# A change to a kernel

A Trainium2 kernel in raw Bass. Each change is traced through the code before it is run; then its result is given, and at the end why.

## The inputs

From the reference program:

~~~python
D_MODEL = 1024
BATCH = 1
SEQ = 2048
DEPTH = 1
GRID_W = 64
CTX_LEN = 256
MIX_W = D_MODEL
HEAD_DIM = 64
GDN_W = MIX_W // 2
HGRN_W = MIX_W - GDN_W
GDN_HEADS = GDN_W // HEAD_DIM
HGRN_HEADS = HGRN_W // HEAD_DIM
CONV_W = 3
CHUNK = 64
D_FF = 4 * D_MODEL
N_MOD = 6
EPS = 1e-6
LB_FLOOR = 1e-30
IN_SIZES = (3 * GDN_W, GDN_W, 4 * GDN_HEADS, HGRN_W, HGRN_W, HGRN_W, HGRN_W, HGRN_W)
N_IN = 4 * GDN_W + 4 * GDN_HEADS + 5 * HGRN_W
kernel_name = 'hybrid_gdn_hgrn2_prefix_dit'
_drawn_inputs = setup_inputs
def setup_inputs(seed: int = 0) -> dict:
    key = jax.random.key(seed)
    ks = jax.random.split(key, 20)
    nrm = lambda k, shape, s: jax.random.normal(k, shape, jnp.float32) * s
    x = nrm(ks[0], (BATCH, SEQ, D_MODEL), 1.0)
    c = nrm(ks[1], (BATCH, D_MODEL), 1.0)
    ctx = nrm(ks[2], (BATCH, CTX_LEN, D_MODEL), 1.0)
    c_ctx = nrm(ks[3], (D_MODEL,), 1.0)
    w_mod = nrm(ks[4], (DEPTH, D_MODEL, N_MOD * D_MODEL), D_MODEL ** -0.5)
    b_mod = nrm(ks[5], (DEPTH, N_MOD * D_MODEL), 0.02)
    norm1_g = 1.0 + nrm(ks[6], (DEPTH, D_MODEL), 0.05)
    norm2_g = 1.0 + nrm(ks[7], (DEPTH, D_MODEL), 0.05)
    w_in = nrm(ks[8], (DEPTH, D_MODEL, N_IN), D_MODEL ** -0.5)
    conv_w = nrm(ks[9], (DEPTH, CONV_W, 3 * GDN_W), CONV_W ** -0.5)
    a_log = jnp.log(jax.random.uniform(ks[10], (DEPTH, 2, GDN_HEADS), jnp.float32, 1.0, 16.0))
    dt_bias = jnp.log(jnp.expm1(jax.random.uniform(ks[11], (DEPTH, 2, GDN_HEADS), jnp.float32, 1e-3, 1e-1)))
    gdn_norm_g = 1.0 + nrm(ks[12], (DEPTH, HEAD_DIM), 0.05)
    hgrn_norm_g = 1.0 + nrm(ks[13], (DEPTH, HEAD_DIM), 0.05)
    lb_logits = nrm(ks[14], (DEPTH, 2, HGRN_W), 0.5)
    w_out = nrm(ks[15], (DEPTH, MIX_W, D_MODEL), MIX_W ** -0.5)
    w_mlp1 = nrm(ks[16], (DEPTH, D_MODEL, D_FF), D_MODEL ** -0.5)
    w_mlp2 = nrm(ks[17], (DEPTH, D_FF, D_MODEL), D_FF ** -0.5)
    final_g = 1.0 + nrm(ks[18], (D_MODEL,), 0.05)
    return {'x': x, 'c': c, 'ctx': ctx, 'c_ctx': c_ctx, 'w_mod': w_mod, 'b_mod': b_mod,
            'norm1_g': norm1_g, 'norm2_g': norm2_g, 'w_in': w_in, 'conv_w': conv_w,
            'a_log': a_log, 'dt_bias': dt_bias, 'gdn_norm_g': gdn_norm_g, 'hgrn_norm_g': hgrn_norm_g,
            'lb_logits': lb_logits, 'w_out': w_out, 'w_mlp1': w_mlp1, 'w_mlp2': w_mlp2, 'final_g': final_g}
def setup_inputs(seed=0):
    import zlib
    import numpy as np
    out = dict(_drawn_inputs(seed))
    spreads = {}
    factors = {'ctx': 6.992, 'c_ctx': 5.646, 'gdn_norm_g': 3.738, 'hgrn_norm_g': 4.815}
    for name, (base, spread) in spreads.items():
        noise = np.random.default_rng([zlib.crc32(name.encode()), seed]).standard_normal(out[name].shape)
        drawn = base * np.exp(spread * noise) if base else spread * noise
        out[name] = __import__('jax').numpy.asarray(drawn.astype(out[name].dtype))
    for name, factor in factors.items():
        out[name] = (out[name] * factor).astype(out[name].dtype)
    return out
~~~

## The kernel

This version passes the check below. Parts that the changes do not touch are left out, as marked.

~~~python
from contextlib import ExitStack
import numpy as np
import concourse.bass as bass
from concourse import mybir
from concourse.alu_op_type import AluOpType as ALU
F32 = mybir.dt.float32
F32R = mybir.dt.float32r
I32 = mybir.dt.int32
ACT = mybir.ActivationFunctionType
AX_X = mybir.AxisListType.X
ds = bass.ds
P = 128
D = 1024
KT = D // P
SEQ, CTX = 2048, 256
TOK = CTX + SEQ
HD = 64
HEADS = 8
# ... lines 19 to 21 left out
CH = 64
NCH = TOK // CH
CCH = CTX // CH
SPOS = CTX + SEQ + CTX
C2 = 128
NL2, NC2 = SEQ // C2, CTX // C2
FF = 4 * D
FT = FF // P
TB = 512
# ... lines 31 to 33 left out
V_BMOD, V_G1, V_G2, V_GF, V_CONV, V_LB, V_GDN, V_HGRN, V_END = 0, 48, 56, 64, 72, 108, 116, 117, 118
K_ID, K_ONE, K_BD = 0, 1, 2
K_INCL, K_EYE, K_L1T, K_LV, K_SEL, K_LAST = 3, 4, 5, 6, 16, 18
K_PAIR = 20
# ... lines 38 to 44 stand in the diff
    m = np.zeros((K_END, P, P), np.float32)
    half = r // CH == c // CH
# ... lines 47 to 52 stand in the diff
    m[K_L1T] = (u // 2 == w // 2) & np.where(back, u > w, u < w)
    for k, s in enumerate((2, 4, 8, 16, 32)):
        blk = u // (2 * s) == w // (2 * s)
        ul, wl = u // s % 2 == 0, w // s % 2 == 0
        m[K_LV + 2 * k] = blk & ul & ~wl
        m[K_LV + 2 * k + 1] = blk & ~ul & wl
    m[K_SEL] = half & (r % CH == CH - 1)
    m[K_SEL + 1] = half & (r % CH == 0)
    m[K_LAST] = r == np.where(back, P - 1, CH - 1)
    m[K_LAST + 1] = r == np.where(back, CH, 0)
    for k in range(7):
        m[K_PAIR + k] = (r >> k + 1 == c >> k + 1) & (r >> k != c >> k)
    for x in range(2):
        m[K_PICK, x * HD:(x + 1) * HD, 2 * (NW_SUM - 1) + x] = 1
        for b in range(NW_SUM):
            m[K_SPREAD + b, 2 * b + x, x * HD:(x + 1) * HD] = 1
# ... lines 69 to 75 left out
def phase_front(nc, e):
# ... lines 77 to 80 left out
    with nc.cleanup_on_exit(), ExitStack() as ctx:
        def sb(n, s, dt=F32):
            return ctx.enter_context(nc.sbuf_tensor(n, s, dt))
        def sem(n):
            return nc.alloc_semaphore(name="n_" + n)
# ... lines 86 to 110 left out
        sq_act, sq_dve, root, inv, diag_ready, bc_ready = (
            sem("sq_a"), sem("sq_d"), sem("root"), sem("inv"), sem("diag"), sem("bc"))
# ... lines 113 to 119 left out
        with nc.Block() as block:
            @block.sync
            def _(sp):
                sp.dma_start(crow[0:8, :], e.c.rearrange("o (r n) -> (o r) n", n=P)).then_inc(crow_in, 16)
                sp.dma_start(crow[8:16, :], e.c_ctx.rearrange("(r n) -> r n", n=P)).then_inc(crow_in, 16)
                sp.dma_start(e.cst[:, :, :], e.consts[:, 0:3, :]).then_inc(const_in, 16)
# ... lines 126 to 159 left out
            def _(pe):
# ... lines 161 to 176 left out
                def spread(b):
                    pe.wait_ge(diag_ready, b + 1)
                    if b >= 2:
                        pe.wait_ge(u_ready, 8 * (b - 1))
                    for a in range(BLOCKS[b][0]):
                        last = nc.tensor.matmul(mp[:, b % 2, a * P:(a + 1) * P], e.ones, diag[:, a, :], start=True, stop=True)
                    last.then_inc(bc_ready, 1)
# ... lines 184 to 200 left out
                spread(0)
                for k in range(3, KT):
                    turn(0, k)
                for b in range(1, 1 + NB):
                    turn(b, 0)
                    spread(b)
# ... lines 207 to 209 left out
            def _(act):
# ... lines 211 to 228 left out
                def square(b, a):
                    t = T0[b] + a
                    tile_in(act, b, a)
                    n = sq_counts(b - 1)[0] if b else 0
                    if n + a:
                        act.wait_ge(sq_act, n + a)
                    nc.scalar.activation(junk[:, :].rearrange("p (i t) -> p i t", t=TB), x_tile(b, a), ACT.Square,
                                         accum_out=ss[:, t:t + 1]).then_inc(sq_act, 1)
                def roots(b):
# ... lines 238 to 241 left out
                    nc.scalar.activation(rs[:, t:t + n], ss[:, t:t + n], ACT.Sqrt, bias=e.eps[:, :], scale=1.0 / D).then_inc(root, 1)
# ... lines 243 to 254 left out
                for a in range(2):
                    square(0, a)
                roots(0)
                for a in range(3):
                    square(1, a)
# ... lines 260 to 262 left out
                for b in range(1 + NB):
                    for k in range(KT + 1):
# ... lines 265 to 268 left out
                        if 1 <= b < NB and 3 <= k < 6:
                            square(b + 1, k - 3)
# ... lines 271 to 273 left out
            def _(dve):
# ... lines 275 to 282 left out
                dve.reciprocal(tmp[:, :], tmp2[:, :]).then_inc(chain, 1)
# ... lines 284 to 294 left out
                def square(b):
                    t = T0[b] + 3
                    tile_in(dve, b, 3)
                    if b > 1:
                        dve.wait_ge(mrow_act, 1)
                        dve.wait_ge(mrow_dve, 1)
                        dve.wait_ge(sq_dve, b - 1)
                    nc.vector.scalar_tensor_tensor(mp[:, 2:4, :] if b > 1 else ur[:, 0:2, :], x_tile(b, 3), 1.0, x_tile(b, 3), ALU.mult, ALU.mult,
                                                   accum_out=ss[:, t:t + 1]).then_inc(sq_dve, 1)
                def inverse(b):
                    t, n = T0[b], BLOCKS[b][0]
                    dve.wait_ge(root, b + 1)
                    dve.reciprocal(rs[:, t:t + n], rs[:, t:t + n]).then_inc(inv, 1)
                    dve.wait_ge(inv, b + 1)
                    if b:
                        dve.wait_ge(bc_ready, b)
                    for a in range(n):
                        last = dve.tensor_scalar(diag[:, a, :], e.ident, rs[:, t + a:t + a + 1], None, ALU.mult)
                    last.then_inc(diag_ready, 1)
# ... lines 314 to 333 left out
                inverse(0)
                square(1)
# ... lines 336 to 348 left out
                for b in range(1 + NB):
                    for k in range(KT + 1):
# ... lines 351 to 354 left out
                        if b == 0 and k == 2:
                            inverse(1)
                        if 1 <= b < NB and k == 4:
                            square(b + 1)
                        if 1 <= b < NB and k == 7:
                            inverse(b + 1)
# ... lines 361 to 365 left out
def phase_project(nc, e):
    with ExitStack() as ctx:
        def sb(n, s, dt=F32):
            return ctx.enter_context(nc.sbuf_tensor(n, s, dt))
        def sem(n):
            return ctx.enter_context(nc.semaphore(n))
        raw = e.p_raw
        whi = sb("p_whi", [P, 2, KT, P], F32R)
# ... lines 374 to 380 stand in the diff
        mw, macc = sb("p_mw", [P, 2, TB]), sb("p_macc", [P, TB])
        w_in = e.p_w_in
        mw_in = [sem("p_mw_in0"), sem("p_mw_in1")]
        m_part, m_acc, m_sums = sem("p_m_part"), sem("p_m_acc"), sem("p_m_sums")
# ... lines 385 to 389 left out
        act_y, sq_ready, ss_done, root_ready, inv_ready, mul_done = (
# ... lines 391 to 397 left out
        def blocks_of(has_ctx):
            out = [(0, CTX, 0, 1, None)] if has_ctx else []
            return out + [(b + 1, TB, CTX + TB * b, CTX + 2 + TB * b, b) for b in range(NB)]
        FULL = blocks_of(True)
# ... lines 402 to 407 stand in the diff
        def bank_read(m, j):
            return group_no(m, (0, 2, 3, 4, 4)[j])
        def tap(m, w):
            return e.cols[:, V_CONV + w * QKV + m:V_CONV + w * QKV + m + 1]
        class Count:
            pass
        def walk(one_kind):
            b = Count()
            b.tile, b.group, b.out, b.ready, b.acty, b.par, b.mul = 1 + QKV, 5 + 5 * QKV, 64 * QKV // 2, QKV // 2, 5 * QKV, 0, 5 * QK
# ... lines 417 to 428 left out
        def dst_of(kind, i, u):
            t = i * 2 + u
            if kind in ("ga", "gb"):
                s = e.sga if kind == "ga" else e.sgb
                return [(s[ds(t, 1), :, :], yrow[u][:, 0:SEQ])]
            if kind == "hq":
                return [(e.shq[ds(t, 1), :, :], yrow[u][:, 0:SEQ])]
            if kind == "hv":
                return [(e.shv[ds(t, 1), :, :], yrow[u][:, :])]
            d = 0 if kind == "hff" else 1
            out = []
            for s, row in ((e.shf, yrow[u]), (e.shk, srow)):
                for h in range(2):
                    out.append((s[ds(t * 2 + h, 1), d * HD:(d + 1) * HD, :], row[h * HD:(h + 1) * HD, :]))
            return out
# ... lines 444 to 449 stand in the diff
                    sp.wait_ge(w_lo, m + 2)
                    sp.dma_start(raw[:, (m + 1) % 2], win[:, :, (m + 2) * P:(m + 3) * P]).then_inc(w_in[(m + 1) % 2], 16)
                def store_ab(dst, rows, src, d):
                    dst = dst.rearrange("c h t -> h c t")
                    for q in range(4):
                        r = src[32 * q + rows:32 * q + rows + HEADS, :].rearrange("h (c t) -> h c t", t=CH)
                        n = TB // CH
# ... lines 457 to 467 left out
                def store(m):
                    y = yrow[m % 2]
                    sp.wait_ge(y_ready[m % 2], m // 2 + 1)
                    k, t = divmod(m, TILES)
                    for h in range(2):
                        d = e.skqv[t % 2 * HD:(t % 2 + 1) * HD, :, t // 2 * 2 + (1, 0, 2)[k] * PAIRS + h, :]
                        r = y[h * HD:(h + 1) * HD, :].rearrange("p (c t) -> p c t", t=CH)
# ... lines 475 to 499 left out
            def _(pe):
                def group(q, blk, m):
                    bank, n, _, _, _ = blk
                    for k in range(KT):
                        for j, (w, h) in enumerate(((whi, e.h_hi), (whi, e.h_lo), (wlo, e.h_hi))):
                            last = nc.tensor.matmul(pg[0:m, bank, 0:n], w[:, q, k, 0:m], h[bank][:, k, :],
                                                    start=(k == 0 and j == 0), stop=(k == KT - 1 and j == 2))
                    last.then_inc(group_full, 1)
                def narrow():
                    steps = [(0, lambda q: slice(CH * q, CH * q + CH), lambda q: 0), (None, lambda q: slice(0, TB), lambda q: q + 1)]
                    for first, cols_of, bank_of in steps:
                        for k in range(KT):
                            for half in (e.h_hi, e.h_lo):
                                for q in range(4):
                                    bank, c = bank_of(q), cols_of(q)
                                    last = nc.tensor.matmul(pg[32 * q:32 * q + AB_W, bank, c], raw[:, 0, k, 0:AB_W],
                                                            half[bank][:, k, c].bitcast(F32),
                                                            start=(k == 0 and half is e.h_hi), stop=(k == KT - 1 and half is e.h_lo))
                                    if first is None and k == KT - 1 and half is e.h_lo:
                                        last.then_inc(group_full, 1)
                        if first is not None:
# ... lines 521 to 533 stand in the diff
                    for s in range(TB // P):
                        last = nc.tensor.matmul(modps[:, c * 4 + s:c * 4 + s + 1], macc[:, s * P:(s + 1) * P],
                                                e.ones[:, 0:1], start=True, stop=True)
                    last.then_inc(m_sums, 1)
                for m in range(QKV):
                    pe.wait_ge(w_lo, m + 2)
# ... lines 540 to 555 stand in the diff
                    bl = blocks_of(has)
                    n = len(bl)
                    late = 1 if kind == "ga" else 0
                    with pe.Fori(0, TILES // 2) as i:
# ... lines 560 to 597 left out
            def _(act):
# ... lines 599 to 605 left out
                for j, (bank, _, _, _, lat) in enumerate(FULL):
                    act.wait_ge(group_full, j + 1)
                    for q in (range(4) if lat is None else (lat,)):
                        r = slice(32 * q, 32 * q + 32)
                        src = pg[r, bank, CH * q:CH * (q + 1)] if lat is None else pg[r, bank, :]
                        to = slice(TB, AL) if lat is None else slice(0, TB)
# ... lines 612 to 623 left out
                def begin(m, j):
                    bank, w, at, _, _ = FULL[j]
                    act.wait_ge(group_full, group_no(m, j))
                    if j == 0:
                        if m == 1:
                            act.wait_ge(ab_out, 16 * 32)
                        elif m:
                            act.wait_ge(y_out[m % 2], 64 * (m // 2))
                    nc.scalar.activation(yrow[m % 2][:, at:at + w], pg[:, bank, 0:w], ACT.Copy, scale=tap(m, 1)).then_inc(begun, 1)
                def silu(m, j):
                    _, w, at, _, _ = FULL[j]
# ... lines 635 to 682 stand in the diff
                def one_kind(kind, col, has, b):
                    bl = blocks_of(has)
                    n = len(bl)
                    with act.Fori(0, TILES // 2) as i:
                        for u in range(2):
# ... lines 688 to 692 left out
                            for j, (bank, w, at, _, lat) in enumerate(bl):
# ... lines 694 to 699 left out
                                src = pg[:, bank, 0:w]
                                base = 0 if has else CTX
                                if lat is not None and kind in ("hq", "hff", "hfb", "hv"):
                                    src = src.rearrange("p (r c) -> p r c", c=GRID_W)
                                    def put(row, back=kind == "hfb"):
                                        v = row[:, CTX - base:CTX - base + SEQ]
# ... lines 706 to 711 left out
                                last = nc.scalar.activation(put(yrow[u]), src, f)
                                if kind in ("hff", "hfb"):
                                    last = nc.scalar.activation(put(srow), src, ACT.Sigmoid, scale=-1.0)
                                last.then_inc(group_free, 1)
                            act.wait_ge(group_free, i * (2 * n) + (b.group + (u + 1) * n))
                            act.sem_inc(act_y, n)
# ... lines 718 to 721 left out
            def _(dve):
# ... lines 723 to 737 left out
                def gate_scans():
                    g, z = ab_g, ab_m
                    dve.wait_ge(ab_d, 3)
                    dve.memset(z, 1.0).then_inc(ab_d, 1)
                    dve.wait_ge(ab_d, 4)
                    dve.memset(z[:, 0:AL:CH], 0.0).then_inc(ab_d, 1)
                    dve.wait_ge(ab_d, 5)
                    dve.tensor_tensor_scan(ab_c, z, g, 0.0, ALU.mult, ALU.add).then_inc(ab_d, 1)
                    dve.wait_ge(ab_d, 6)
                    dve.memset(z[:, 0:AL:CH], 1.0).then_inc(ab_d, 1)
                    dve.memset(z[:, CH - 1:AL:CH], 0.0).then_inc(ab_d, 1)
                    dve.wait_ge(ab_d, 8)
                    dve.tensor_tensor_scan(g[:, ::-1], z[:, ::-1], g[:, ::-1], 0.0, ALU.mult, ALU.add).then_inc(ab_d, 1)
                def conv(m, j):
                    _, w, at, _, _ = FULL[j]
                    y, s = yrow[m % 2], 5 * m + j
                    c = j * TB
                    lo, hi = (1 if j < 2 else 0), (w - 1 if j in (0, 4) else w)
                    dve.wait_ge(begun, s + 1)
                    dve.scalar_tensor_tensor(y[:, at + lo:at + w], pgf[:, c + lo - 1:c + w - 1], tap(m, 0), y[:, at + lo:at + w],
                                             ALU.mult, ALU.add).then_inc(conv_a, 1)
                    dve.wait_ge(conv_a, s + 1)
                    if 1 <= j < 4:
# ... lines 761 to 800 stand in the diff
                            t = b.tile + u
                            split((t + 1) % 2, i * 2 + (t + 2))
                            tile = i * 2 + u
                            if kind in ("hff", "hfb"):
# ... lines 805 to 808 left out
                                dve.wait_ge(act_y, i * 10 + (b.acty + 5 * u + 5))
                                dve.tensor_scalar(yrow[u][:, :], yrow[u][:, :], par[:, 0:1], par[:, 1:2], ALU.mult, ALU.add).then_inc(mul_done, 1)
                                dve.tensor_scalar(srow[:, :], srow[:, :], par[:, 0:1], None, ALU.mult).then_inc(mul_done, 1)
                                dve.wait_ge(mul_done, i * 4 + (b.mul + 2 * u + 2))
                                dve.sem_inc(y_ready[u], 1)
                            if kind == "hq":
                                dve.wait_ge(act_y, i * 8 + (b.acty + 4 * u + 4))
                                dve.tensor_scalar(yrow[u][:, 0:SEQ], yrow[u][:, 0:SEQ], float(HD) ** -0.5, None, ALU.mult).then_inc(mul_done, 1)
                                dve.wait_ge(mul_done, i * 2 + (b.mul + u + 1))
# ... lines 818 to 828 left out
def context_rows(eng, e, n):
    src = {"f": e.shf, "k": e.shk, "v": e.shv}[n]
    eng.dma_start(e.c_rows[n], src[:, :, 0:CTX].rearrange("h p t -> p h t")).then_inc(e.c_in[n], 16)
def context_scans(dve, e, first, end):
    f, sc = e.c_rows["f"], e.c_s
    one = e.ones[0:HD, 0:C2 - 1], e.ones[HD:P, 0:C2 - 1]
# ... lines 835 to 838 left out
        last = dve.tensor_tensor_scan(sc[HD:P, h, a + 1:b], f[HD:P, h, a:b - 1], one[1], 1.0, ALU.mult, ALU.mult)
# ... lines 840 to 849 left out
def lane_rows(eng, e):
    lo, hi = slice(0, HD), slice(HD, P)
    for g in range(2):
        tok = g * C2
        ahead, back = CTX + tok, CTX + SEQ - C2 - tok
# ... lines 855 to 861 left out
def phase_gdn(nc, e):
    with nc.cleanup_on_exit(), ExitStack() as ctx:
        def sb(n, s, dt=F32):
            return ctx.enter_context(nc.sbuf_tensor(n, s, dt))
        def sem(n):
            return nc.alloc_semaphore(name=n)
        W = [2, PAIRS, CH]
# ... lines 869 to 872 left out
        kqa, kvb, qb = sb("g_kqa", [P, 2, 2, PAIRS, CH]), sb("g_kvb", [P, 2, 2, PAIRS, CH]), sb("g_qb", [P, *W])
# ... lines 874 to 920 left out
        def halves(h):
            return slice(h * HD, (h + 1) * HD)
# ... lines 923 to 945 left out
        with nc.Block() as block:
            @block.sync
            def _(sp):
                prime(sp, o_out)
                def load_rows(i, n):
                    for g in range(2):
                        v = e.sgam[g][ds(chunks(i, n)[g], 1)].rearrange("c (a h) t -> h c a t", h=2)
                        for h in range(2):
                            sp.dma_start(grow[h * HD:(h + 1) * HD, g:g + 1],
                                         v[h].unsqueeze(0).to_broadcast([HD, 1, PAIRS, CH])).then_inc(grow_in, 16)
# ... lines 956 to 1016 left out
            def _(pe):
# ... lines 1018 to 1070 left out
                def inverse(t):
                    return lambda r, g, a: t[r, a % 2, 2 * g + a // 2, :]
                def part(t, first, second):
                    def view(r, y, a):
                        at = (first, second)[a // 2] + a % 2 * CH
                        return banks(t)[r, y, at:at + CH]
# ... lines 1077 to 1130 left out
                def body(i, n, a, c, pre):
                    m = n - 1
                    def product(l):
# ... lines 1134 to 1139 left out
                        turn(turned_at(pa, l), inverse(tt))
                        to_channels(straight(pa, l), tile(nn), inverse(tt)).then_inc(tx_done, 1)
# ... lines 1142 to 1146 left out
                    def late_product(l):
# ... lines 1148 to 1150 left out
                        turn(turned_at(pc, l), inverse(tt2))
                        to_channels(straight(pc, l), tile(nn2), inverse(tt2)).then_inc(tx2_done, 1)
# ... lines 1153 to 1184 left out
                    def tz():
                        pe.wait_ge(pred2_done, at(i, m, 3, 3))
                        pe.sem_inc(go, 1)
                        across(side(pb, 1), inverse(tt2), tile(z)).then_inc(tz_done, 1)
# ... lines 1189 to 1244 left out
            def _(act):
# ... lines 1246 to 1254 left out
                def first():
                    act.dma_start(msk[:, :, :], e.consts[:, K_INCL:K_PAIR + 1, :]).then_inc(const_in, 16)
# ... lines 1257 to 1262 left out
                    for d in range(2):
                        for h in range(2):
                            n = 2 * d + h
                            at_w = slice(2 * d + 1, 2 * d + 5, 3) if h else slice(2 * d, 2 * d + 6, 5)
# ... lines 1267 to 1517 left out
def phase_hgrn_context(nc, e):
    with ExitStack() as ctx:
        def sb(n, s, dt=F32):
            return ctx.enter_context(nc.sbuf_tensor(n, s, dt))
        def sem(n):
            return ctx.enter_context(nc.semaphore(n))
# ... lines 1524 to 1568 left out
def phase_hgrn_chunks(nc, e):
    with nc.cleanup_on_exit(), ExitStack() as ctx:
        def sb(n, s, dt=F32):
            return ctx.enter_context(nc.sbuf_tensor(n, s, dt))
        def sem(n):
            return nc.alloc_semaphore(name=n)
        def lanes(n, s):
            return [sb(f"b_{n}{g}", s) for g in range(2)]
        def turns(n, s, first=None):
# ... lines 1578 to 1592 left out
        py = ctx.enter_context(nc.psum_tensor("b_py", [P, PAIRS, C2], F32))
# ... lines 1594 to 1641 left out
        with nc.Block() as block:
            @block.sync
            def _(sp):
                lo, hi = slice(0, HD), slice(HD, P)
# ... lines 1646 to 1649 left out
                def place(g, i, m):
                    if i is None:
                        tok = (2 * m + g) * C2
                        return tok, CTX + tok, SEQ - C2 - tok
                    return (i * (4 * C2) + (2 * m + g) * C2, i * (4 * C2) + (CTX + (2 * m + g) * C2),
# ... lines 1655 to 1680 left out
                def f_back(g, i, m):
                    f_free(g, i, m)
                    sp.dma_start(fb[g][m % 2][hi], heads(e.shf, hi, place(g, i, m)[2] + CTX)).then_inc(f_in[g][m % 2], 16)
# ... lines 1684 to 1698 left out
                def k_back(g, i, m):
                    k_free(g, i, m)
                    sp.dma_start(ks[g][m % 2][hi], heads(e.shk, hi, place(g, i, m)[2] + CTX)).then_inc(k_in[g][m % 2], 16)
# ... lines 1702 to 1704 left out
                def first():
                    for x in range(2):
                        r = slice(x * HD, x * HD + HD)
                        sp.dma_start(msk[r], e.consts[r, K_PAIR:K_PAIR + NA, r]).then_inc(const_in, 16)
# ... lines 1709 to 1772 left out
            def _(pe):
                lo, hi = slice(0, HD), slice(HD, P)
# ... lines 1775 to 1829 left out
                def sums(g, i, m):
                    p = m % 2
                    pe.wait_ge(a_up[g], at(i, m, NA, NA))
                    pe.wait_ge(vt_ready[g], at(i, m, 1, 1))
                    pe.wait_ge(kt_ready[g], at(i, m, 1, 1))
                    pe.sem_inc(go, 1)
                    pz = px[:, :, :, :].rearrange("p x h d -> p x (h d)")
                    def values(t, cross):
                        for a in range(PAIRS):
                            for x in range(2):
                                k = slice(x * HD, x * HD + HD)
                                q = 1 - x if cross else x
                                for y in (lo, hi):
                                    last = nc.tensor.matmul(pz[y, q, a * HD:a * HD + HD], vt[g][p][k, a, y], t[k, 2 * a + (y == hi), :],
                                                            start=(a == 0 and not cross), stop=(a == PAIRS - 1 and cross))
                        return last
                    values(am[g][p], False).then_inc(o_half[g], 1)
                    pe.wait_ge(o_half[g], at(i, m, 1, 1))
                    pe.wait_ge(a_last[g], at(i, m, 1, 1))
                    pe.sem_inc(go, 1)
                    values(ax[g][p], True).then_inc(o_full[g], 1)
                    tail_space(pe, g, i, m, vt_ready, d_taken)
                    pe.sem_inc(go, 1)
                    new = py[:, :, :].rearrange("p a (y d) -> p (a y) d", y=2)
                    for h in range(HEADS):
                        r = slice(h % 2 * HD, h % 2 * HD + HD)
                        for x in range(2):
                            last = nc.tensor.matmul(new[x * HD:x * HD + HD, h, :], kdt[:, h, x, :], vt[g][p][:, h // 2, r],
                                                    start=True, stop=True)
                    last.then_inc(d_full[g], 1)
# ... lines 1860 to 1870 left out
                def body(i, j, a, c, pre):
                    for l in range(L2):
# ... lines 1873 to 1880 left out
                        if c and l in (1, 3):
                            sums(l // 2, i, j - 1)
# ... lines 1883 to 1888 left out
            def _(act):
                lo, hi = slice(0, HD), slice(HD, P)
# ... lines 1891 to 2005 left out
            def _(dve):
# ... lines 2007 to 2038 left out
                def tail(g, i, m):
# ... lines 2040 to 2042 left out
                    for r, slot in ((slice(0, HD), n), (slice(HD, P), back)):
# ... lines 2044 to 2046 left out
                def head(g, i, m):
# ... lines 2048 to 2053 left out
                    lo, hi = slice(0, HD), slice(HD, P)
# ... lines 2055 to 2070 left out
def phase_hgrn_states(nc, e):
    NS = NC2 + NL2
    with ExitStack() as ctx:
        def sb(n, s, dt=F32):
            return ctx.enter_context(nc.sbuf_tensor("s_" + n, s, dt))
        def sem(n):
            return ctx.enter_context(nc.semaphore("s_" + n))
        st = sb("st", [P, 4, NL2, HD])
        o, sq = sb("o", [P, 2, SEQ]), sb("sq", [P, SEQ])
        R = 2 * NW_SUM
        rt, gs = sb("rt", [R, 2, P]), sb("gs", [P, 1 + NL2, HEADS])
        yb, gb = sb("yb", [P, 2, SEQ]), sb("gb", [P, 2, SEQ])
        ps = ctx.enter_context(nc.psum_tensor("s_ps", [P, SEQ], F32))
        pn = ctx.enter_context(nc.psum_tensor("s_pn", [R, P], F32))
        bc = ctx.enter_context(nc.psum_tensor("s_bc", [P, 3, TB], F32))
        sb("apart", [P, 6 * P + R])
        G, at = TB // CH, nc.sbuf_base
        e.y_at = at
        qd = sb("qd", [P, 2, 2, SEQ])
        pick, spread = sb("pick", [P, 2 * R - 2]), sb("spread", [R, NW_SUM, P])
# ... lines 2091 to 2095 left out
        const_in, decays, scanned, ordered, full, o_sum, squared, normed, root, inv, spread_done, done, gated, gated_last = (
            sem(n) for n in ("const", "gs", "scan", "ord", "full", "o", "sqd", "nrm", "root", "inv", "bc", "done", "gated", "gated_last"))
        with nc.Block() as block:
            @block.sync
            def _(sp):
                sp.dma_start(pick[:, :], e.consts[:, K_PICK, 0:2 * R - 2]).then_inc(const_in, 16)
                sp.dma_start(spread[:, :, :], e.consts[0:R, K_SPREAD:K_SPREAD + NW_SUM, :]).then_inc(const_in, 16)
# ... lines 2103 to 2132 left out
            def _(pe):
# ... lines 2134 to 2143 left out
                def sums(a):
                    pe.wait_ge(squared, a + 1)
                    if a:
                        pe.wait_ge(root, a)
                    for b in range(NW_SUM):
                        k = 2 * (NW_SUM - 1 - b)
                        last = nc.tensor.matmul(pn[:, :], pick[:, k:k + R], sq[:, b * P:(b + 1) * P],
                                                start=(b == 0), stop=(b == NW_SUM - 1))
                    last.then_inc(normed, 1)
                def spreads(a, some):
                    pe.wait_ge(inv, a + 1)
                    for b in some:
# ... lines 2156 to 2158 left out
                        for k in range(TB // P):
                            last = nc.tensor.matmul(bc[:, n % 3, k * P:(k + 1) * P], spread[:, b * (TB // P) + k, :], rt[:, a % 2, :],
                                                    start=True, stop=True)
                        last.then_inc(spread_done, 1)
# ... lines 2163 to 2169 left out
                sums(0)
                outputs(2)
                sums(1)
# ... lines 2173 to 2176 left out
                sums(2)
                spreads(2, range(3))
                sums(3)
# ... lines 2180 to 2182 left out
            def _(act):
# ... lines 2184 to 2189 left out
                def square(a):
                    act.wait_ge(o_sum, a + 1)
                    if a:
                        act.wait_ge(normed, a)
                    nc.scalar.activation(sq[:, :], o[:, a % 2], ACT.Square).then_inc(squared, 1)
                def roots(a):
                    act.wait_ge(normed, a + 1)
                    if a >= 2:
                        act.wait_ge(spread_done, NB * (a - 1))
                    nc.scalar.activation(rt[:, a % 2, :], pn[:, :], ACT.Sqrt, bias=e.eps[0:R, :], scale=1.0 / HD).then_inc(root, 1)
# ... lines 2200 to 2204 left out
                square(0)
# ... lines 2206 to 2208 left out
                square(1)
                order(6)
                order(7)
                for a in range(1, PAIRS):
                    if a + 1 < PAIRS:
                        roots(a)
                        square(a + 1)
# ... lines 2216 to 2218 left out
            def _(dve):
# ... lines 2220 to 2233 left out
                def inverse(a):
                    dve.wait_ge(root, a + 1)
                    dve.reciprocal(rt[:, a % 2, :], rt[:, a % 2, :]).then_inc(inv, 1)
                def scale(a):
                    cols = TB // ROWS
                    for b in range(NB):
                        n = NB * a + b
                        dve.wait_ge(spread_done, n + 1)
# ... lines 2242 to 2253 left out
                inverse(0)
                scan(3)
                inverse(1)
                for a in range(PAIRS):
# ... lines 2258 to 2260 left out
                    if 1 <= a < PAIRS - 1:
                        inverse(a + 1)
# ... lines 2263 to 2318 left out
def phase_merge(nc, e):
    G = TB // CH
    with ExitStack() as ctx:
        def sb(n, s, dt=F32):
            return ctx.enter_context(nc.sbuf_tensor(n, s, dt))
        def sem(n):
            return ctx.enter_context(nc.semaphore(n))
        of = [e.y_of, sb("y_of1", [P, G, PAIRS, HD])]
# ... lines 2327 to 2339 left out
        added, squared, summed, root, inv, scaled, turned, gated = (
            sem("y_" + n) for n in ("add", "sq", "sum", "root", "inv", "scaled", "turned", "gated"))
# ... lines 2342 to 2345 left out
        with nc.Block() as block:
# ... lines 2347 to 2392 left out
            def _(act):
# ... lines 2394 to 2396 left out
                def square(b):
                    act.wait_ge(added, b + 1)
                    if b >= 1:
                        act.wait_ge(summed, b)
                    nc.scalar.activation(sq[:, :, :, :], of[b % 2][:, :, :, :], ACT.Square).then_inc(squared, 1)
                def roots(b):
                    act.wait_ge(summed, b + 1)
                    nc.scalar.activation(ms[:, :, :], ms[:, :, :], ACT.Sqrt, bias=e.eps[:, :], scale=1.0 / HD).then_inc(root, 1)
# ... lines 2405 to 2447 left out
            def _(dve):
# ... lines 2449 to 2467 left out
                def sums(b):
                    dve.wait_ge(squared, b + 1)
                    if b >= 1:
                        dve.wait_ge(scaled, b)
                    dve.tensor_reduce(ms[:, :, :], sq[:, :, :, :], AX_X, ALU.add).then_inc(summed, 1)
                def scale(b):
                    p = b % 2
                    dve.wait_ge(root, b + 1)
                    dve.reciprocal(ms[:, :, :], ms[:, :, :]).then_inc(inv, 1)
# ... lines 2477 to 2499 left out
def phase_out(nc, e):
    FC = FF // D
    with ExitStack() as ctx:
        def sb(n, s, dt=F32):
            return ctx.enter_context(nc.sbuf_tensor("o_" + n, s, dt))
        def sem(n):
            return ctx.enter_context(nc.semaphore("o_" + n))
# ... lines 2507 to 2515 left out
        bank = ctx.enter_context(nc.psum_tensor("o_pg", [P, 4, TB], F32))
# ... lines 2517 to 2526 left out
        x_added, sq_done, root, inv, scaled = sem("x_added"), sem("sq"), sem("root"), sem("inv"), sem("scaled")
# ... lines 2528 to 2581 left out
        with nc.Block() as block:
# ... lines 2583 to 2812 left out
            def _(act):
# ... lines 2814 to 2824 left out
                def take_p1(i):
# ... lines 2826 to 2829 left out
                    nc.scalar.activation(part[:, 0], bank[:, BX, :], ACT.Copy).then_inc(p1_ready, 1)
# ... lines 2831 to 2837 left out
                def rectify(i, k, src, to):
# ... lines 2839 to 2841 left out
                    nc.scalar.activation(to, to, ACT.Square).then_inc(f_ready, 1)
                def f_unit(i, q):
                    t = f_tile(i)
                    if q == 2:
                        act.wait_ge(product, 7 * i + 3)
                        f_free(act, i)
                        nc.scalar.activation(t[:, 0, 0], quarter(bank[:, BX, :]), ACT.Relu).then_inc(c11_act, 1)
                        act.wait_ge(c11_act, i - M1 + 1)
                        nc.scalar.activation(t[:, 0, 0], t[:, 0, 0], ACT.Square).then_inc(f_ready, 1)
# ... lines 2851 to 2854 left out
                def squares(i):
# ... lines 2856 to 2859 left out
                    act.wait_ge(root, norm_no(i))
# ... lines 2861 to 2865 left out
                def roots(i):
# ... lines 2867 to 2870 left out
                    nc.scalar.activation(rs[:, :], ss[:, :], ACT.Sqrt, bias=e.eps[:, :], scale=1.0 / D).then_inc(root, 1)
# ... lines 2872 to 2932 left out
            def _(dve):
# ... lines 2934 to 2947 left out
                def combine(i, q):
                    dve.wait_ge(product, 7 * i + q + 1)
                    if q == 1:
# ... lines 2951 to 2955 left out
                        dve.tensor_tensor(place(i, "u2"), like(i, bank[:, BY, :]), like(i, part[:, 0]), ALU.add).then_inc(u2_ready, 1)
                    if q == 2 and is_x(i):
                        x_got(dve, i)
                        t = x_tile(i)[:, 0, 0:TB]
                        dve.tensor_tensor(t, bank[:, BX, :], t, ALU.add).then_inc(c11_dve, 1)
                    if q == 3:
                        dve.tensor_tensor(place(i, "u3"), like(i, bank[:, BY, :]), like(i, part[:, 0]), ALU.add).then_inc(u3_ready, 1)
                    if q == 4:
                        dve.wait_ge(u3_ready, i + 1)
                        dve.tensor_tensor(place(i, "c22"), like(i, bank[:, BV, :]), place(i, "u3"), ALU.add).then_inc(c22_ready, 1)
                    if q == 5:
                        dve.wait_ge(c22_ready, i + 1)
                        dve.tensor_tensor(place(i, "c21"), like(i, bank[:, BZ, :]), place(i, "u3"), ALU.add).then_inc(c21_ready, 1)
                    if q == 6:
                        dve.wait_ge(u2_ready, i + 1)
                        dve.tensor_tensor(place(i, "c12"), like(i, bank[:, BV, :]), place(i, "u2"), ALU.add).then_inc(c12_ready, 1)
# ... lines 2972 to 2977 left out
                def inverse(i):
                    n = i if i < M1 else NW + i - (N - NW)
                    dve.wait_ge(root, n + 1)
                    dve.reciprocal(rs[:, :], rs[:, :]).then_inc(inv, 1)
# ... lines 2982 to 3021 left out
def program(nc, a):
# ... lines 3023 to 3027 left out
    e.w_out, e.w_mlp1, e.w_mlp2, e.consts, e.out = (a[n] for n in ("w_out", "w_mlp1", "w_mlp2", "consts", "out"))
    with ExitStack() as ctx:
        def dram(n, s):
            return nc.dram_tensor("scr_" + n, s, F32, kind="Internal").ap()
        def sb(n, s, dt=F32):
            return ctx.enter_context(nc.sbuf_tensor(n, s, dt))
# ... lines 3034 to 3044 left out
        e.ident, e.ones, e.onebd = e.cst[:, K_ID, :], e.cst[:, K_ONE, :], e.cst[:, K_BD, :]
# ... lines 3046 to 3080 left out
~~~

## The check

Each version is built for the chip and then run in the instruction-level simulator with its race detector on. The run must end, and the outputs must be finite and agree with the reference within bounds. A version can fail by a data race, a semaphore race, a deadlock, NaN or inf, wrong values, a read of memory that it has not written, or a refusal by the build. The simulator fills memory that was never written with NaN and refuses most reads of bytes that still belong to an earlier tile. The race detector takes semaphore waits and drains, with what follows from them, as order. Queue order serves between TensorE's matmuls and transposes, except in the row-tile case below; on another engine it does not order a compute instruction's write after an earlier compute instruction's read, whatever the distance. It also counts as data races, when nothing orders them, two engines on one PSUM bank and 32-partition quadrant, reads included; two matmuls from different row tiles of one tiling mode into one bank and quadrant; and two Pool instructions in which different Q7 cores both read or both write the same 16 partitions, the cores being counted from each operand's start partition. A wait on an engine's compute instruction covers its earlier compute instructions. Most reads of SBUF or PSUM bytes last written under another tensor's name are refused, padding included.

## Change 1, to the kernel above

~~~diff
--- before.py
+++ after.py
@@ -38,7 +38,8 @@
 K_PICK = K_PAIR + 7
 K_SPREAD = K_PICK + 1
 NW_SUM = SEQ // P
-K_END = K_SPREAD + NW_SUM
+K_FAN = K_SPREAD + NW_SUM
+K_END = K_FAN + 1
 def constants():
     r = np.arange(P)[:, None]
     c = np.arange(P)[None, :]
@@ -47,6 +48,7 @@
     m[K_ID] = r == c
     m[K_ONE] = 1
     m[K_BD] = half
+    m[K_FAN] = (r % 32 == 0) & (c < HD) | (r % 32 == 16) & (c >= HD)
     u, w, back = r % CH, c % CH, c // CH == 1
     m[K_INCL] = np.where(back, u >= w, u <= w)
     m[K_EYE] = np.where(u == w, -1, 0)
@@ -374,7 +376,7 @@
         wlo = sb("p_wlo", [P, 2, KT, P], F32R)
         yrow = [sb("p_y%d" % u, [P, TOK]) for u in range(2)]
         srow = sb("p_s", [P, TOK])
-        rt = sb("p_rt", [P, 2, TB])
+        fan = sb("p_fan", [P, P])
         par = sb("p_par", [P, 4])
         pg = ctx.enter_context(nc.psum_tensor("p_pg", [P, 5, 512], F32))
         pn = ctx.enter_context(nc.psum_tensor("p_pn", [P, 3, 512], F32))
@@ -402,6 +404,9 @@
         QKV, QK = 3 * TILES, 2 * TILES
         pgf = pg[:, :, :].rearrange("p b t -> p (b t)")
         AL = TB + CTX // 4
+        rt = sb("p_rt", [P, AL])
+        fan_in, spread_done = sem("p_fan_in"), sem("p_spread")
+        pick = e.onebd[:, HD - 16:HD + 16]
         ab_y, ab_g, ab_m, ab_c = (yrow[1][:, x * AL:(x + 1) * AL] for x in range(4))
         def group_no(m, j):
             return 5 + 5 * m + j + 1
@@ -444,6 +449,7 @@
         with nc.Block() as block:
             @block.sync
             def _(sp):
+                sp.dma_start(fan[:, :], e.consts[:, K_FAN, :]).then_inc(fan_in, 16)
                 sp.wait_ge(group_full, 5)
                 sp.dma_start(raw[:, 0], win[:, :, P:2 * P]).then_inc(w_in[0], 16)
                 def load(m):
@@ -521,13 +527,29 @@
                             last.then_inc(group_full, 1)
                 pe.wait_ge(w_in[0], 16)
                 narrow()
-                def sums(m, j):
-                    s = 5 * m + j
-                    pe.wait_ge(sq_ready, s + 1)
-                    if s >= 3:
-                        pe.wait_ge(root_ready, s - 2)
-                    _, w, at, _, _ = FULL[j]
-                    nc.tensor.matmul(pn[:, s % 3, 0:w], e.onebd, srow[:, at:at + w], start=True, stop=True).then_inc(ss_done, 1)
+                def sums(m):
+                    pe.wait_ge(sq_ready, 5 * m + 5)
+                    if m:
+                        pe.wait_ge(mul_done, 5 * m)
+                    for q in range(4):
+                        nc.tensor.matmul(pn[32 * q:32 * q + 32, 0, :], pick, srow[:, CTX + TB * q:CTX + TB * (q + 1)], start=True, stop=True)
+                    for q in range(4):
+                        last = nc.tensor.matmul(pn[32 * q:32 * q + 32, 1, 0:CH], pick, srow[:, CH * q:CH * (q + 1)], start=True, stop=True)
+                    last.then_inc(ss_done, 1)
+                def spread(m, first):
+                    pe.wait_ge(inv_ready, m + 1)
+                    if first:
+                        pe.wait_ge(fan_in, 16)
+                        for q in range(3):
+                            r = slice(32 * q, 32 * q + 32)
+                            last = nc.tensor.matmul(pn[:, q, :], fan[r, :], rt[r, 0:TB], start=True, stop=True)
+                    else:
+                        pe.wait_ge(mul_done, 5 * m + 2)
+                        nc.tensor.matmul(pn[:, 0, :], fan[96:P, :], rt[96:P, 0:TB], start=True, stop=True)
+                        for q in range(4):
+                            r = slice(32 * q, 32 * q + 32)
+                            last = nc.tensor.matmul(pn[:, 1, CH * q:CH * (q + 1)], fan[r, :], rt[r, TB:AL], start=True, stop=True)
+                    last.then_inc(spread_done, 1)
                 def mod_sums(c, released):
                     pe.wait_ge(m_acc, c + 1)
                     pe.wait_ge(group_free, released)
@@ -540,16 +562,11 @@
                     for j, blk in enumerate(FULL):
                         pe.wait_ge(group_free, bank_read(m - 1, j) if m else j + 1)
                         group((m + 1) % 2, blk, P)
-                        if j == 0 and 1 <= m <= QK:
-                            sums(m - 1, 3)
-                        if j == 1 and 1 <= m <= QK:
-                            sums(m - 1, 4)
-                        if j == 1 and m < QK:
-                            sums(m, 0)
-                        if j == 3 and m < QK:
-                            sums(m, 1)
-                        if j == 4 and m < QK:
-                            sums(m, 2)
+                        if 1 <= m <= QK:
+                            if j == 1:
+                                sums(m - 1)
+                            if j >= 3:
+                                spread(m - 1, j == 3)
                     if m % TILES == TILES - 1:
                         mod_sums(m // TILES, group_no(m, 0))
                 def one_kind(kind, col, has, b):
@@ -635,48 +652,40 @@
                     y = yrow[m % 2][:, at:at + w]
                     act.wait_ge(group_free, group_no(m, j))
                     nc.scalar.activation(y, y, ACT.Silu).then_inc(act_y, 1)
-                    if m < QK:
-                        act.wait_ge(act_y, 5 * m + j + 1)
-                        if m:
-                            act.wait_ge(ss_done, 5 * (m - 1) + j + 1)
-                        nc.scalar.activation(srow[:, at:at + w], y, ACT.Square).then_inc(sq_ready, 1)
-                def root(m, j):
-                    s = 5 * m + j
-                    w = FULL[j][1]
-                    act.wait_ge(ss_done, s + 1)
-                    if s >= 2:
-                        act.wait_ge(mul_done, s - 1)
+                def square(m, j):
+                    _, w, at, _, _ = FULL[j]
+                    act.wait_ge(act_y, 5 * m + j + 1)
+                    if m and j == 0:
+                        act.wait_ge(ss_done, m)
+                    nc.scalar.activation(srow[:, at:at + w], yrow[m % 2][:, at:at + w], ACT.Square).then_inc(sq_ready, 1)
+                def root(m):
+                    act.wait_ge(ss_done, m + 1)
+                    if m:
+                        act.wait_ge(spread_done, 2 * m)
                     f = float(HD) if m < TILES else 1.0
-                    nc.scalar.activation(rt[:, s % 2, 0:w], pn[:, s % 3, 0:w], ACT.Sqrt,
+                    nc.scalar.activation(rt[:, :], pn[:, 0:2, :].rearrange("p b t -> p (b t)")[:, 0:AL], ACT.Sqrt,
                                          bias=(e.eps64 if m < TILES else e.eps)[:, :], scale=f).then_inc(root_ready, 1)
                 for m in range(QKV):
                     if m == 0:
                         begin(0, 0)
                         silu(0, 0)
+                        square(0, 0)
                         gate_logs()
                     split(m % 2, 16 * ((m + 2) // 2 + 1), group_no(m, 0) - 1)
                     if m:
                         begin(m, 0)
-                    if 1 <= m <= QK:
-                        root(m - 1, 3)
-                    if m:
                         silu(m, 0)
                     begin(m, 1)
                     if 1 <= m <= QK:
-                        root(m - 1, 4)
-                    if m < QK:
-                        root(m, 0)
-                    begin(m, 2)
-                    silu(m, 1)
-                    begin(m, 3)
-                    silu(m, 2)
-                    if m < QK:
-                        root(m, 1)
-                    begin(m, 4)
-                    if m < QK:
-                        root(m, 2)
-                    silu(m, 3)
-                    silu(m, 4)
+                        root(m - 1)
+                    if 1 <= m < QK:
+                        square(m, 0)
+                    for j in range(1, 5):
+                        if j < 4:
+                            begin(m, j + 1)
+                        silu(m, j)
+                        if m < QK:
+                            square(m, j)
                     if m >= QK:
                         act.wait_ge(act_y, 5 * m + 5)
                         act.sem_inc(y_ready[m % 2], 1)
@@ -761,40 +770,38 @@
                         dve.wait_ge(begun, s + 2)
                     dve.scalar_tensor_tensor(y[:, at:at + hi], pgf[:, c + 1:c + 1 + hi], tap(m, 2), y[:, at:at + hi],
                                              ALU.mult, ALU.add).then_inc(group_free, 1)
-                def norm(m, j):
+                def inverse(m):
+                    dve.wait_ge(root_ready, m + 1)
+                    dve.reciprocal(rt[:, :], rt[:, :]).then_inc(inv_ready, 1)
+                def norm(m, j, bank, wave):
                     _, w, at, _, _ = FULL[j]
-                    y, s = yrow[m % 2][:, at:at + w], 5 * m + j
-                    r = rt[:, s % 2, 0:w]
-                    dve.wait_ge(root_ready, s + 1)
-                    dve.reciprocal(r, r).then_inc(inv_ready, 1)
-                    dve.wait_ge(inv_ready, s + 1)
-                    dve.tensor_tensor(y, y, r, ALU.mult).then_inc(mul_done, 1)
+                    y = yrow[m % 2][:, at:at + w]
+                    dve.wait_ge(spread_done, 2 * m + wave)
+                    dve.tensor_tensor(y, y, pn[:, bank, 0:w], ALU.mult).then_inc(mul_done, 1)
                 for m in range(QKV):
+                    before = 1 <= m <= QK
                     if m == 0:
                         conv(0, 0)
                         gate_rows()
                     split(m % 2, m + 3)
                     if m:
                         conv(m, 0)
-                    if 1 <= m <= QK:
-                        norm(m - 1, 3)
-                        norm(m - 1, 4)
+                    if before:
+                        inverse(m - 1)
+                    conv(m, 1)
+                    if m == 0:
+                        gate_scans()
+                    conv(m, 2)
+                    if before:
+                        for q in range(3):
+                            norm(m - 1, q + 1, q, 1)
+                    conv(m, 3)
+                    if before:
+                        norm(m - 1, 4, 0, 2)
+                        norm(m - 1, 0, 1, 2)
                         dve.wait_ge(mul_done, 5 * m)
                         dve.sem_inc(y_ready[(m - 1) % 2], 1)
-                    if m == 0:
-                        conv(0, 1)
-                        gate_scans()
-                    if m < QK:
-                        norm(m, 0)
-                    if m:
-                        conv(m, 1)
-                    conv(m, 2)
-                    if m < QK:
-                        norm(m, 1)
-                    conv(m, 3)
                     conv(m, 4)
-                    if m < QK:
-                        norm(m, 2)
                 def one_kind(kind, col, has, b):
                     with dve.Fori(0, TILES // 2) as i:
                         for u in range(2):
~~~

### Trace

1. The hunks, in order.
- Constants: new plane `K_FAN`, `K_END` grows by one; `m[K_FAN]` has rows 0, 32, 64, 96 set on columns 0..63 and rows 16, 48, 80, 112 on columns 64..127.
- `rt [P,2,TB]` is replaced by `fan [P,P]`; the new `rt` is `[P,AL]`, AL = 512 + 64 = 576; new semaphores `fan_in`, `spread_done`; `pick = e.onebd[:, 48:80]`.
- SP: one DMA into `fan`, `fan_in` += 16.
- PE: `sums(m)` (eight matmuls into `pn` banks 0, 1), `spread(m, first)` (`pn` banks 0..2), called at j = 1, 3, 4 of trip m for tile m-1.
- ACT: `square` split from `silu`; `root(m)` once per tile over 576 columns of `pn`; new issue order.
- DVE: `inverse(m)`; `norm` now reads `pn`; new order; `y_ready` increment moved after `conv(m, 3)`.

2. Sizes. `TILES` is left out; 3·512 columns over P = 128 give QKV = 12, so TILES = 4, QK = 8, NB = 4. `FULL[0]` has w = 256, at = 0; `FULL[j]` has w = 512, at = 256 + 512(j-1). SBUF per partition: `rt` falls from 4096 to 2304 bytes, `fan` adds 512, a net drop. `pn` keeps three banks.

3. Values. `pick` is [128, 32]: columns 0..15 are `onebd` columns 48..63 (ones on rows 0..63), columns 16..31 are columns 64..79 (ones on rows 64..127). In quadrant q, partitions 32q..32q+15 hold head 0's sum of squares and 32q+16..32q+31 head 1's, for latent block q in bank 0 and context tokens 64q..64q+63 in bank 1. `fan[r, :]` takes local row 0 to output partitions 0..63 and local row 16 to 64..127, matching the heads. `norm(m-1, q+1, q, 1)` pairs block q with bank q; `norm(m-1, 4, 0, 2)` takes bank 0 from `rt[96:P]`; `norm(m-1, 0, 1, 2)` reads `pn[:, 1, 0:256]`, filled in four 64-column pieces. The indexing is consistent.

4. Written before read? `root` reads flat columns 0..575 of `pn[:, 0:2, :]`: bank 0 whole and bank 1 columns 0..63, all 128 partitions, each written by `sums` before `ss_done`. It writes all of `rt`. `fan` is read after `pe.wait_ge(fan_in, 16)`. Every matmul has start=True, stop=True, so written-bits of earlier groups play no part. `norm` has a single PSUM input, which VectorE allows.

5. `sums` matmuls. Both operands start at partition 0 with K = 128; outputs start at 0, 32, 64, 96. These are column tiles of one row tile, which the Trainium skill, "PSUM — Partial Sum Buffer", allows in one bank on disjoint partitions. `narrow()` has the same output placement, `pg[32*q:32*q+AB_W, ...]`, including 96.

6. Counts. `sq_ready`: five squares per tile, `sums(m)` waits 5m+5. `ss_done`, `root_ready`, `inv_ready`: one per tile, eight in all. `spread_done`: two per tile; `norm` waits 2m+1 or 2m+2. `mul_done` ends at 40 = `5 * QK`, as `b.mul` expects.
- `sums(m)` overwrites banks 0, 1 after `mul_done >= 5m`: all norms of tile m-1 have finished.
- `square(m, 0)` waits `ss_done >= m`, so `srow` has been read by `sums(m-1)`; squares j ≥ 1 are issued after that wait.
- `root(m)` writes `rt` after `spread_done >= 2m`, both waves of tile m-1.
- Wave 1 overwrites `pn` after `inv_ready >= m+1`, which follows `root_ready >= m+1`, so `root`'s read is done.
- Wave 2 waits `mul_done >= 5m+2`: the norms on banks 0 and 1 are done; the third norm reads bank 2, which wave 2 leaves alone.

7. Deadlock, trip m = 1. PE: group(1,0), group(1,1), `sums(0)` needs `sq_ready` 5 from ACT's trip 0, which needs only trip-0 work. ACT: begin(1,0), silu(1,0), begin(1,1), `root(0)`. DVE: conv(1,0), `inverse(0)` waits `root(0)`. Does group(1,1) need DVE work after `inverse(0)`? It waits `bank_read(0,1)` = group_no(0,2) = 8, from conv(0,2); silu(1,0) waits 11, from conv(1,0). Both come earlier. PE j = 3: `spread(0, True)` needs `inv_ready` 1, available. DVE conv(1,2) waits `begun` for begin(1,3), needing group(1,3), issued before the spread. The norms then wait `spread_done` 1. conv(1,3) needs begin(1,4), so group(1,4), which precedes wave 2; wave 2 needs `mul_done` 2, given before conv(1,3). ACT order: begin 2, silu 1, begin 3, silu 2, begin 4, silu 3; begin(1,3) follows silu(1,1), needing conv(1,1) complete, needing begin(1,2), already issued. The chain closes. Trip 8 handles tile 7 the same way without squares.

8. `y_ready` order. In trip 8 DVE increments `y_ready[1]` for tile 7; ACT increments `y_ready[1]` for tile 9 after `act_y` 50, which follows begin(9,0) and its wait on `y_out[1]`, the store of tile 7. Ordered. `y_ready[0]` for tile 8 follows the store of tile 6 likewise.

9. Row tiles in `spread`. Operands `fan[r, :]` and `rt[r, ...]` have K = 32 and start at partition 32q; the Trainium skill, "TensorE: Matmul & The Clock Gate", states that the row tile comes from the operands' start partition and that such matmuls run concurrently. So q = 0..3 are four row tiles of one mode (32 rows, 128 columns).
- Wave 1: `pn[:, q, :]`, q = 0, 1, 2: row tile q into bank q, one bank each. No sharing.
- Wave 2, first matmul: row tile 96 into bank 0. Row tile 0 wrote bank 0 in wave 1; `mul_done >= 5m+2` follows `spread_done` 2m+1, posted by the last wave-1 matmul, and a wait covers earlier instructions. Ordered.
- Wave 2, loop: `pn[:, 1, CH*q:CH*(q+1)]` for q = 0..3: columns 0..63, 64..127, 128..191, 192..255 of bank 1, M = 128, so all four quadrants each. Do four row tiles write one bank and quadrant with nothing between them? The loop holds no wait; only `last` increments `spread_done`. Queue order does not serve across row tiles, by the check's own rule, and the Trainium skill, "PSUM — Partial Sum Buffer", states that different row tiles may not use one bank at once, disjoint columns being no protection for bank collisions. The q = 0 and q = 1 matmuls form an unordered pair in bank 1, first in `spread(0, False)` at trip 1, j = 4.

10. Remaining places. `mod_sums` writes `modps`, whose allocation is left out; whether it aliases `pn` cannot be read from the printed lines. The third norm on bank 2 is ordered before the next wave 1 through `sums(m+1)`'s wait on `mul_done`. A plain-F32 matmul with operands at partition 96 is a listed tile position, so a build refusal is only a small possibility.

11. Weighing. Values, coverage, counts and liveness close in steps 3 to 8. The pair in step 9 is present on every schedule, since it lies in four consecutive PE instructions with no semaphore, and it is reached in trip 1 once the build accepts the kernel. The detector should report a PSUM bank conflict between row tiles in bank 1 of `pn`, ahead of any output comparison.

Verdict before the run: it fails with a data race (chance of passing: 6 in 100).

### Result

The version failed with a data race.

~~~text
PsumBankConflict: PSUM bank conflict (core 0): PE WRITE(p_pn) and the earlier PE WRITE(p_pn) both use PSUM bank 6, partitions 0-31, and nothing orders them: the earlier instruction is PE instruction #593 and engine PE is only synchronized with PE instructions through #567. PSUM collision: two Tensor Engine matmuls from different row tiles (stationary operands at SBUF partitions 0 and 32, tiling mode 32x128) write the same PSUM bank quadrant (partitions 0-127 and 0-127) without ordering. The PE array runs different row tiles of one tiling mode concurrently; on trn2 this is NRT error 1004 (PSUM_COLLISION) at 4 or more fp32 columns per matmul and silently wrong sums at 1-2 columns.
Prior Instruction I-1819 :  PE Matmult out=[dt.float32@p_pn_set+512:[[1536, 128], [1, 64]]] in=[dt.float32@p_rt_set+512:[[576, 32], [1, 64]], dt.float32@p_fan_set:[[128, 32], [1, 128]]] start_tensor_calc=True stop_tensor_calc=True tile_size=(32, 128) tile_position=(0, 0) 
Current Instruction I-1820 :  PE Matmult out=[dt.float32@p_pn_set+576:[[1536, 128], [1, 64]]] in=[dt.float32@p_rt_set+18944:[[576, 32], [1, 64]], dt.float32@p_fan_set+4096:[[128, 32], [1, 128]]] start_tensor_calc=True stop_tensor_calc=True tile_size=(32, 128) tile_position=(32, 0) 
~~~

## Trying a fix

Step 9 found this pair: #593 (I-1819) and I-1820 are q = 0 and q = 1 of `spread(0, False)`, row tiles 0 and 32, both in bank 6, `pn` bank 1. Each later piece must wait for the previous one's completion; with eight banks allocated, order costs less than separate banks.

~~~diff
--- before.py
+++ after.py
@@ -406,5 +406,5 @@
         AL = TB + CTX // 4
         rt = sb("p_rt", [P, AL])
-        fan_in, spread_done = sem("p_fan_in"), sem("p_spread")
+        fan_in, spread_done, piece_done = sem("p_fan_in"), sem("p_spread"), sem("p_piece")
         pick = e.onebd[:, HD - 16:HD + 16]
         ab_y, ab_g, ab_m, ab_c = (yrow[1][:, x * AL:(x + 1) * AL] for x in range(4))
@@ -549,5 +549,9 @@
                         for q in range(4):
                             r = slice(32 * q, 32 * q + 32)
+                            if q:
+                                pe.wait_ge(piece_done, 3 * m + q)
                             last = nc.tensor.matmul(pn[:, 1, CH * q:CH * (q + 1)], fan[r, :], rt[r, TB:AL], start=True, stop=True)
+                            if q < 3:
+                                last.then_inc(piece_done, 1)
                     last.then_inc(spread_done, 1)
                 def mod_sums(c, released):
~~~

Three increments per tile match the waits 3m+1 to 3m+3, so each row tile enters bank 1 only after the previous one has completed, and every wait is fed by an earlier PE instruction. The wave 1 matmuls keep separate banks. The new risk is one more semaphore; a hidden fault could lie in left-out lines or in work after trip 1, which the first run never reached. The counts traced there close, so passing is likely. Chance of passing: 85 in 100.

The patched version passed the check.

The passing run confirms that three waits on `piece_done` order the four row tiles in bank 1 for every tile; the patched version was not run on a chip. It cures the fault and gives up the overlap of those four pieces. "order costs less than separate banks" rests on no measurement.

## Why change 1 failed

The rule stands in the message and in the check, as step 9 gave it: different row tiles of one tiling mode may not write one bank and quadrant unsynchronized, and disjoint columns do not help. Before the change, the matmuls into `pn` took `e.onebd` and `srow` over all 128 partitions, a single row tile, where queue order serves.

With 64 columns per matmul, the message gives error 1004 on trn2; not run on a chip.

The trace in hindsight. Step 9 decided it. Step 2 inferred `TILES` = 4, step 8 relied on `y_out` increments in left-out lines, and step 10 left `modps` open. The result settles step 10's doubt about a build refusal: the kernel was built and reached this loop, and the patched version keeps `fan[96:P, :]`. It also passes with `mod_sums` unchanged, which clears `modps` for the simulator only. The trace named no second fault, and the passing run showed none.

To carry over. When a change adds matmuls whose operands cover only part of the 128 partitions and start at different partitions, list the row tile, tiling mode, bank and quadrants of each output; two row tiles of one tiling mode that meet in one bank and quadrant need a semaphore wait or a drain between them, or separate banks, even on disjoint columns.
